# A change to a kernel

A Trainium2 kernel in raw Bass. Each change is traced through the code before it is run; then its result is given, and at the end why.

## The inputs

From the reference program:

~~~python
D_MODEL = 2048
BATCH = 1
SEQ = 256
DEPTH = 1
HEAD_DIM = 64
MIX_WIDTH = D_MODEL
SWA_WIDTH = 3 * MIX_WIDTH // 8
SWA_HEADS = SWA_WIDTH // HEAD_DIM
SWA_KV_HEADS = SWA_HEADS // 3
SWA_GROUP = SWA_HEADS // SWA_KV_HEADS
WINDOW = 128
SWA_BLOCK = 128
REL_BUCKETS = 32
REL_MAX_DIST = 128
GLA_WIDTH = 3 * MIX_WIDTH // 8
GLA_HEADS = 4
GLA_DV = GLA_WIDTH // GLA_HEADS
GLA_DK = GLA_DV // 2
GLA_LOWRANK = 16
GLA_CHUNK = 64
GATE_NORMALIZER = 16.0
GATE_LOG_MIN = -1.0
SB_WIDTH = MIX_WIDTH - SWA_WIDTH - GLA_WIDTH
SB_HEADS = SB_WIDTH // HEAD_DIM
SB_BLOCK = 128
D_FF = 4 * D_MODEL
RMS_EPS = 1e-6
NEG_INF = -1e30
PROJ_SIZES = (
    SWA_WIDTH, SWA_KV_HEADS * HEAD_DIM, SWA_KV_HEADS * HEAD_DIM,
    GLA_HEADS * GLA_DK, GLA_HEADS * GLA_DK, GLA_WIDTH, GLA_WIDTH, GLA_LOWRANK,
    SB_WIDTH, SB_WIDTH, SB_WIDTH,
)
PROJ_WIDTH = sum(PROJ_SIZES)
HEAD_DIM_2 = 128
N_Q_HEADS = 8
N_KV_HEADS = 2
GQA_GROUP = N_Q_HEADS // N_KV_HEADS
ATTN_WIDTH = N_Q_HEADS * HEAD_DIM_2
def setup_inputs(seed=0):
    out = dict(first_inputs(seed))
    for name, value in second_inputs(seed + 1).items():
        if name != "x":
            out[name + "_2"] = value
    return out
def setup_inputs(seed=0):
    import zlib
    import numpy as np
    out = dict(_drawn_inputs(seed))
    spreads = {}
    factors = {'swa_sinks': 4.109,
     'gla_gate_b': 4.218,
     'gla_norm': 3.739,
     'sb_out_norm': 2.838,
     'rel_bias_table_2': 8.0,
     'b_ada_2': 2.762,
     'pre_norm_g_2': 8.0,
     'post_norm_g_2': 8.0,
     'attn_sink_2': 8.0,
     'pool_scale_2': 8.0,
     'b_merge_2': 39.248,
     'swa_out_norm': 2.961}
    for name, (base, spread) in spreads.items():
        noise = np.random.default_rng([zlib.crc32(name.encode()), seed]).standard_normal(out[name].shape)
        drawn = base * np.exp(spread * noise) if base else spread * noise
        out[name] = __import__('jax').numpy.asarray(drawn.astype(out[name].dtype))
    for name, factor in factors.items():
        out[name] = (out[name] * factor).astype(out[name].dtype)
    return out
~~~

## The kernel

This version passes the check below. Parts that the changes do not touch are left out, as marked.

~~~python
import math
from contextlib import ExitStack
import numpy as np
import concourse.bass as bass
from concourse import mybir
from concourse.alu_op_type import AluOpType as ALU
P = 128
D_MODEL = 2048
TOK = 256
NT = TOK // P
KC = D_MODEL // P
NW = 512
D_FF = 4 * D_MODEL
EPS = 1e-6
NEG = -1e30
HD = 64
SWA_HEADS, SWA_KV, SWA_GROUP, SWA_W = 12, 4, 3, 768
GLA_HEADS, GLA_DK, GLA_DV, GLA_RANK, GLA_CHUNK = 4, 96, 192, 16, 64
SB_HEADS, SB_W = 8, 512
Q_HEADS2, KV_HEADS2, HD2 = 8, 2, 128
POOL_SIZES = (2, 4, 8, 16)
PGW = 256
PAD = max(POOL_SIZES) // 2
BUCKETS = 32
WINDOW = 128
TAB = 512
BUCKET_ROWS = BUCKETS + 1
RAW, SPLIT, AHEAD = 8, 4, 3
SUB = 2
WARM_UP = (2, 3, 4)
ADA_W = 3 * D_MODEL // 4
GRP = 32
FOLD = slice(32, 32 + GRP)
ADA_ROWS = 3 * D_MODEL // P
V_MIX, V_MLP, V_PRE, V_GAIN, V_C, V_POOL, V_FIN, V_MER, V_COLS = 0, 16, 32, 48, 64, 80, 88, 104, 136
C_ID, C_TRI, C_REV, C_SUFFIX, C_STRICT, C_NEG, C_ONES, C_CHUNK = range(8)
def constants():
# ... lines 38 to 45 left out
    def buckets(n, exact, span):
        f = np.float32
        ratio = np.log(np.maximum(n, 1).astype(f) / f(exact)).astype(f) / f(math.log(WINDOW / exact))
        large = exact + (ratio * f(span - exact)).astype(np.int32)
        return np.where(n < exact, n, np.minimum(large, span - 1))
# ... lines 51 to 58 left out
    one = np.ascontiguousarray(one.transpose(1, 0, 2))
    edge = np.ones((len(POOL_SIZES), 2, PAD), np.float32)
    for g, w in enumerate(POOL_SIZES):
        for k in range(PAD):
            edge[g, 0, k] = np.float32(w) / np.float32(min(k + w // 2, w))
            edge[g, 1, k] = np.float32(w) / np.float32(min(w // 2 + PAD - k, w))
    return mats, one, edge
SWA_END = SWA_W + 2 * SWA_KV * HD
BLR_AT = SWA_END + 2 * GLA_HEADS * GLA_DK + 2 * GLA_HEADS * GLA_DV
SB_AT = BLR_AT + GLA_RANK
TAIL_AT = SWA_END + 4 * NW
ALL = tuple(range(KC // SUB))
IN_COLS = [(0, NW), (NW, NW), (2 * NW, SWA_END - 2 * NW),
# ... lines 72 to 77 left out
    def block(w, col, n, pairs, lhs, bank, first=True, last=True, turned=0):
        return [(w, P * SUB * p, col, n, lhs, SUB * p, bank, first and k == 0, last and k == len(pairs) - 1, turned)
                for k, p in enumerate(pairs)]
# ... lines 81 to 97 left out
STRAIGHT = straight_subs()
QUARTERS = 4
ADA_OPS = [0, 2, 4, 6, 7, 9, 11, 13, 14, 16, 18, 20, 21, 23, 25, 27, 28, 30, 32, 34, 35, 37, 39, 41, 42, 44, 46, 48,
           49, 51, 53, 55]
ADA_LOADS = [5 + 7 * _v // 2 for _v in range(16)]
MLP_SUBS, MERGE_SUBS = 8 * len(ALL), 3 * len(ALL)
PHASE = {}
# ... lines 105 to 110 left out
SUBS = _at
OUT_AT = 8 * len(IN_COLS)
STAGES = []
def stage(phase, slot, name, P=0, A=0, D=0, G=0):
    STAGES.append((phase, slot, name, dict(P=P, A=A, D=D, G=G)))
# ... lines 116 to 125 left out
stage("P1", 23, "in2", A=1)
for _g, _s in enumerate((24, 30, 36)):
    stage("P1", _s, f"swa_L{_g}", P=1, D=4)
    if _g == 1:
        stage("P1", 31, "in3", A=1)
    stage("P1", _s + 2, f"swa_E{_g}", A=2)
    if _g == 2:
        stage("P1", 39, "sb_T0", P=1, A=1, D=1)
    stage("P1", _s + 4, f"swa_S{_g}", P=1, A=1, D=3)
    if _g == 2:
        stage("P1", 40, "in4", A=1)
    stage("P1", _s + 5, f"swa_V{_g}", P=1, D=1)
stage("P1", 42, "sb_T1", P=1, A=1, D=1)
stage("P1", 43, "sb_Z0", P=1, A=2)
# ... lines 140 to 164 left out
stage("P1", 78, "swa_M", D=1)
stage("P1", 79, "gla_F", P=1, D=1)
stage("P1", 79, "in9", A=1)
stage("P1", 81, "gla_G0", P=1, D=1)
stage("P1", 82, "gla_G1", P=1, D=1)
stage("P1", 84, "gla_G2", P=1, D=1)
stage("P1", 86, "mix_T0", P=4, A=4, D=4)
stage("P1", 87, "in10", A=1)
stage("P1", 88, "mix_T1", P=1, A=1, D=1)
stage("P1", 89, "gla_O", P=1, A=1, G=2)
stage("P1", 90, "gla_R", A=1)
stage("P1", 92, "gla_N", D=1)
stage("P1", 94, "mix_T2", P=3, A=3, D=3)
for _n, _s in enumerate((100, 103, 111, 119)):
    stage("P1", _s, f"out{_n}", D=2)
    stage("P1", min(_s + 2, 119), f"res_T{_n}", P=2, A=2, D=2)
    stage("P1", min(_s + 2, 119), f"out_sq{_n}", A=2)
for _j in range(4):
    stage("P2", 8 * _j + 7, f"up{_j}", A=1, D=1)
    stage("P2", 8 * _j + 8, f"hid{_j}", A=1, D=1)
stage("P2", 34, "mlp_rms", D=3)
for _n in range(4):
    if _n == 3:
        stage("P2", 58, "ada_fold", D=2)
    stage("P2", 39 + 8 * _n, f"down{_n}", A=4, D=4)
stage("P3", -1, "mod", P=1, D=1)
stage("P3", -1, "fin_stat", D=3, G=1)
stage("P3", -1, "h2_T0", P=4, A=4, D=12)
stage("P3", 0, "h2_scale", D=4)
for _k in range(4):
    stage("P3", 2 + _k, f"h2_T{_k + 1}", P=1, A=1, D=2)
stage("P3", 7, "inb0", A=1)
stage("P3", 8, "gate_sum", P=1, D=1)
stage("P3", 9, "gate_row", P=1, D=1)
stage("P3", 10, "x_fin0", D=1)
stage("P3", 12, "x_fin1", D=1)
stage("P3", 15, "inb1", A=1)
stage("P3", 16, "u_pads", G=1)
for _g, _s in enumerate((17, 24, 31, 38)):
    stage("P3", _s, f"win_L{_g}", P=1, D=4)
    if _g in (1, 2):
        stage("P3", _s, f"inb{_g + 1}", A=1)
    stage("P3", _s + 2, f"win_E{_g}", A=2)
    if _g == 3:
        stage("P3", 40, "inb4", A=1)
    stage("P3", _s + 3, f"win_M{_g}", D=3)
    if _g == 3:
        stage("P3", 42, "pool_0", D=3)
    stage("P3", _s + 5, f"win_S{_g}", P=1, A=1, D=1)
    if _g == 3:
        stage("P3", 43, "pool_1", D=4)
    stage("P3", _s + 6, f"win_V{_g}", P=1, D=1)
stage("P3", 45, "pool_2", D=5)
stage("P3", 46, "pool_3", D=6)
stage("P3", 47, "inb5", A=1)
stage("P3", 48, "pool_W", P=1, A=1, D=1)
stage("P3", 50, "ya0", A=1, D=2)
stage("P3", 55, "inb6", A=1)
stage("P3", 57, "ya1", A=1, D=2)
stage("P3", 63, "inb7", A=1)
stage("P3", 65, "yp0", A=1, D=2)
stage("P3", 71, "inb8", A=1)
stage("P3", 71, "yp1", A=1, D=2)
stage("P4", 7, "gate_a", A=1)
stage("P4", 15, "gate_p", A=1)
stage("P4", 19, "br_a", D=1)
stage("P4", 23, "br_p", A=1, D=3)
for _n in range(4):
    stage("P5", 8 * _n + 7, f"o{_n}", A=2, D=1 if _n < 3 else 3)
stage("P5", 31, "fin", D=8, G=1)
def counts():
    total = dict(P=0, A=0, D=0, G=0)
    base, turn, by_slot = {}, {}, {}
    for phase, (_, _, turns) in PHASE.items():
        begin = dict(total)
        for ph, slot, name, steps in STAGES:
            if ph == phase:
                base[name] = (phase, dict(total), steps)
                by_slot.setdefault((phase, slot), []).append(name)
                for e in total:
                    total[e] += steps[e]
        turn[phase] = {e: total[e] - begin[e] if turns else 0 for e in total}
        if turns:
            for e in total:
                total[e] = begin[e] + turns * turn[phase][e]
    return base, turn, by_slot
BASE, TURN, BY_SLOT = counts()
assert [s[:2] for s in STAGES] == sorted([s[:2] for s in STAGES]), "stages in the order of their slots"
def step(e, name, k, turn=None):
    phase, before_, steps = BASE[name]
    assert 0 <= k <= steps[e], (e, name, k)
    n = before_[e] + k
    return n if turn is None else turn * TURN[phase][e] + n
def done(e, name, turn=None):
    return step(e, name, BASE[name][2][e], turn)
def program(nc, t, out):
    f32, f32r = mybir.dt.float32, mybir.dt.float32r
    ACT = mybir.ActivationFunctionType
    AX = mybir.AxisListType
    ctx = ExitStack()
    with ctx:
        def sem(name):
            return ctx.enter_context(nc.semaphore(name))
        KB = 1024
        base = (nc.sbuf_base + 31) // 32 * 32
        room = nc.sbuf_usable_end - base
        ctx.enter_context(nc.sbuf_tensor("fence", [P, room // 4 - 16], f32))
        def put(name, at, shape, dt=f32):
            size = (4 * int(np.prod(shape[1:])) + 31) // 32 * 32
            assert at + size <= room - 64, (name, at, size, room)
            return nc.alloc_sbuf_tensor_at(name, shape, dt, offset=base + at), at + size
# ... lines 276 to 279 left out
        X_AT = at
# ... lines 281 to 292 left out
        AR = at
        Y_AT = (room - 64 - 32 * KB) // 32 * 32
        y_hi, _ = put("Y_hi", Y_AT, [P, KC, TOK], f32r)
        y_lo, _ = put("Y_lo", Y_AT + 16 * KB, [P, KC, TOK], f32r)
        swa, at = put("swa", AR, [P, NT, SWA_END])
        sbp, at = put("sbp", at, [P, NT, 3 * SB_W])
        gla, at = put("gla", at, [P, NT, SB_AT - SWA_END])
        M1_AT = at
        bias1, at = put("bias1", M1_AT, [P, SWA_HEADS, TOK])
        HT_AT = at
        heads_T, at = put("heads_T", HT_AT, [HD, 16, TOK])
        PR_AT = at
        probs, at = put("probs", PR_AT, [P, 1536])
        probs_T, at = put("probs_T", at, [P, 1536])
        soft, at = put("soft", at, [P, 1536])
        assert at <= room - 64, (at, room)
        onehot, _ = put("onehot_sb", PR_AT, [BUCKET_ROWS, 2, TAB])
        rel, _ = put("rel_sb", PR_AT + 4 * KB, [BUCKET_ROWS, SWA_HEADS + Q_HEADS2])
        tab, _ = put("tab_sb", PR_AT + 8 * KB, [SWA_HEADS, 2, TAB])
        GW = GLA_HEADS * GLA_DK
        GV = GLA_HEADS * GLA_DV
        lg, at = put("log_gate", M1_AT, [P, NT, GW])
        e_dec, at = put("e_dec", at, [P, NT, GW])
        e_inv, at = put("e_inv", at, [P, NT, GW])
        e_end, at = put("e_end", at, [P, NT, GW])
        assert at <= HT_AT
        qd_T, at = put("qd_T", HT_AT, [GLA_DK, NT, GLA_HEADS, P])
        ki_T, at = put("ki_T", at, [GLA_DK, NT, GLA_HEADS, P])
        sc_T, at = put("sc_T", at, [P, NT, GLA_HEADS, P])
        blr_T, at = put("blr_T", at, [GLA_RANK + 1, TOK])
        gw, at = put("gw_sb", at, [GLA_RANK + 1, GW])
        dec, at = put("decay", at, [GLA_DK, GLA_HEADS, 2 * NT])
        assert at <= PR_AT
        state, at = put("state", PR_AT, [GLA_DK, 3, GLA_HEADS, GLA_DV])
        k_inv, at = put("k_inv", PR_AT + 9 * KB, [P, NT, GW])
        ada_w, at = put("ada_w", AR, [P, 2, ADA_W])
        hid, at = put("hid", at, [P, NT, NW])
        x_nf, at = put("x_nf", at, [P, NT, NW])
        norm_f, at = put("norm_f", at, [P, D_MODEL])
        acc, at = put("ada_acc", at, [P, ADA_W])
        acc_T, at = put("ada_acc_T", at, [P, ADA_W])
        at = max(at, AR + 48 * KB)
        ada_sum, at = put("ada_sum", at, [P, QUARTERS * ADA_W // GRP])
        gate_T, _ = put("gate_T", at, [KC, P])
        b_ada, at = put("b_ada", at, [ADA_ROWS, P])
        post, at = put("post_gain", at, [KC, P])
        gate_v, at = put("gate_v", at, [P, KC])
        row, at = put("gate_row", at, [P, D_MODEL])
        assert at <= Y_AT, (at, Y_AT)
        y_n, _ = put("y_n", X_AT, [P, NT, D_MODEL])
        tmp_T, _ = put("tmp_T", X_AT + 16 * KB, [P, 4, NW])
        bias2, at2 = put("bias2", X_AT, [P, NT, Q_HEADS2, TOK])
        q2_T, at2 = put("q2_T", at2, [P, Q_HEADS2, TOK])
        k2_T, at2 = put("k2_T", at2, [P, KV_HEADS2, TOK])
        probs2, at2 = put("probs2", at2, [P, 4, TOK])
        w_grp, at3 = put("w_grp", X_AT, [P, 4, 2, PGW])
        pl_T, at3 = put("pl_T", at3, [P, 8, TOK])
        assert at2 <= X_AT + 32 * KB
        ya, at = put("ya", AR, [P, Q_HEADS2, TOK])
        v2, at = put("v2", at, [P, NT, KV_HEADS2 * P])
        probs2_T, at = put("probs2_T", AR + 12 * KB, [P, 4, 2, P])
        ga, at = put("ga", at, [P, 8, TOK])
        yp, _ = put("yp", at, [P, 8, TOK])
        u, at = put("u", at, [P, 8, PAD + TOK + PAD])
        gp, at = put("gp", at, [P, 8, TOK])
        sums, at = put("window_sums", at, [P, 2, 2, PAD + TOK + PAD])
        assert at <= AR + 48 * KB
        pool_edge, _ = put("pool_edge", AR + 10 * KB, [P, 4, 2, PAD])
        sig, _ = put("sig", AR, [P, 2, 4, TOK])
        m_hi, at = put("M_hi", AR + 16 * KB, [P, KC, TOK], f32r)
        m_lo, at = put("M_lo", at, [P, KC, TOK], f32r)
        o_sb, _ = put("o_sb", AR, [P, NT, D_MODEL])
        sq, _ = put("sq", X_AT, [P, NT, NW])
        G = ctx.enter_context(nc.psum_tensor("G", [P, 2, NT, NW], f32))
        S = ctx.enter_context(nc.psum_tensor("S", [P, 4, NW], f32))
        gate_row = nc.dram_tensor("gate_scratch", (KC, P), f32, kind="Internal").ap()
        scratch = nc.dram_tensor("bias_scratch", (SWA_HEADS + Q_HEADS2, TAB), f32, kind="Internal").ap()
        ident = mats[:, C_ID, :]
        OPER = {"X": (x_hi, x_lo), "Y": (y_hi, y_lo), "M": (m_hi, m_lo)}
        raw_in = [sem(f"raw_in{k}") for k in range(RAW)]
        hi_ready = sem("hi_ready")
        lo_ready = sem("lo_ready")
        used = sem("used")
        pe_side, act_side, dve_side, pool_side = (sem(n) for n in ("pe_side", "act_side", "dve_side", "pool_side"))
        SIDE = dict(P=pe_side, A=act_side, D=dve_side, G=pool_side)
        x_in = [sem(f"x_in{k}") for k in range(4)]
        ident_in, vecs_in, gate_out, gate_in = (sem(n) for n in ("ident_in", "vecs_in", "gate_out", "gate_in"))
        const_in, gate_w_in, table_in, tab_out, bias1_in, bias2_in = (sem(n) for n in (
            "const_in", "gate_w_in", "table_in", "tab_out", "bias1_in", "bias2_in"))
        b_ada_in, norm_f_in, post_in, pool_in, grp_in = (sem(n) for n in (
            "b_ada_in", "norm_f_in", "post_in", "pool_in", "grp_in"))
        ada_in = [sem(f"ada_in{k}") for k in range(2)]
        ada_free = sem("ada_free")
        c_ready, setup = sem("c_ready"), sem("setup")
        out_done = sem("out_done")
        zeros_ready = sem("zeros_ready")
        def enter(eng, name, turn=None):
            phase, before_, _ = BASE[name]
            for e in "PADG":
                if before_[e]:
                    n = before_[e]
                    eng.wait_ge(SIDE[e], n if turn is None else turn * TURN[phase][e] + n)
        def walk(eng, main, stages, ahead, first, unrolled=()):
            for phase, (at0, n, turns) in PHASE.items():
# ... lines 397 to 419 left out
        def count(s, loop, k=0):
            return s + k if loop is None else loop[0] * loop[1] + s + k
        def x_chunks(name):
            k = int(name[-1])
            return list(range(4 * k, 4 * k + 4))
        def mix_chunks(name):
            return {"0": [0, 1, 2, 3, 4, 5, 12, 13], "1": [14, 15], "2": list(range(6, 12))}[name[-1]]
        def last_chunks(name):
            k = int(name[-1])
            return list(range(8)) if k == 0 else [2 * k + 6, 2 * k + 7]
        def chunked(tile):
            return tile[:, :, :].rearrange("p a (c q) -> p (a c) q", q=TOK)
        block = ctx.enter_context(nc.Block())
        def width(s):
            a0, n0, _ = PHASE["P1"]
            return STRAIGHT["P1"][s][3] if s < a0 + n0 else NW
        @block.sync
        def _(sp):
            def load(s, loop, w, row0, col, n):
                if s >= RAW:
                    sp.wait_ge(lo_ready, count(s, loop, 1 - RAW))
                k = s % RAW
                sp.dma_start(raw[:, k, :, 0:n], w[row0:row0 + P * SUB, col].rearrange("(c p) n -> p c n", p=P)
                             ).then_inc(raw_in[k], 16)
            def load_dyn(s, loop, w, row0, col):
                sp.wait_ge(lo_ready, count(s, loop, 1 - RAW))
                k = s % RAW
                sp.dma_start(raw[:, k, :, :], w[row0, col].rearrange("(c p) n -> p c n", p=P)
                             ).then_inc(raw_in[k], 16)
            def load_x(k):
                sp.dma_start(x[:, :, NW * k:NW * (k + 1)], t["x"][:, NW * k:NW * (k + 1)]
                             .rearrange("(t p) n -> p t n", p=P)).then_inc(x_in[k], 16)
            def straight(phase):
                at0 = PHASE[phase][0]
                for s, (w, row0, col, n, *_r) in enumerate(STRAIGHT[phase]):
                    if phase == "P1" and s in (1, 3, 5):
                        load_x((s + 1) // 2)
                    load(at0 + s, None, t[w], row0, slice(col, col + n), n)
# ... lines 458 to 491 left out
        def _(pe):
            def swap(out_, in_):
                return nc.tensor.transpose(out_, in_, ident)
# ... lines 495 to 524 left out
            def warm_up(n):
                for _ in range(n):
                    nc.tensor.matmul(S[:, 3, :], soft[:, 0:P], soft[:, 0:NW], start=True, stop=True)
            waits = {}
            def need(phase, s, e, value):
                waits.setdefault((phase, s), []).append((SIDE[e], value))
# ... lines 531 to 602 left out
            def turn_chunks(name, src, chunks, i=None, gain=None):
                enter(pe, name.replace("res_T", "out"), i)
                for k in range(len(chunks) // 2):
                    if name.startswith("res_T"):
# ... lines 607 to 617 left out
            def fold(out_, c0, n):
                nc.tensor.matmul(out_, b_ada[:, :], mats[0:ADA_ROWS, C_ID, c0:c0 + n], start=True, stop=False,
                                 skip_group_check=True)
                sums = ada_sum[:, 4 * c0:4 * (c0 + n)].rearrange("p (c q) -> p q c", q=P // GRP)
                for q in range(P // GRP):
                    ins = nc.tensor.matmul(out_[GRP * q:GRP * (q + 1), :], mats[:, C_CHUNK, FOLD], sums[:, q, :],
                                           start=False, stop=True, skip_group_check=True)
                ins.then_inc(pe_side, 1)
            def cols(tile, at=0):
                return lambda c: (lambda tt: tile[:, tt, P * (c - at):P * (c - at + 1)])
            def stages(name, i):
# ... lines 629 to 646 left out
                if name == "mod":
# ... lines 648 to 653 left out
                    return
                enter(pe, name, i)
                if name == "bias_tab":
                    pe.wait_ge(table_in, 48)
# ... lines 658 to 768 left out
                                               gla[r, tt, GW + GLA_DK * h:GW + GLA_DK * (h + 1)],
                                               gla[r, tt, v:v + GLA_DV], start=True, stop=True)
                    ins.then_inc(pe_side, 1)
                elif name == "gla_O":
                    for tt in range(NT):
                        for h in range(GLA_HEADS):
                            v = 2 * GW + GLA_DV * h
                            c_ = slice(GLA_DV * (h % 2), GLA_DV * (h % 2 + 1))
                            b_ = 2 * tt + h // 2
                            inter = [n for n in (2 * tt, 2 * tt + 1) if n > 0]
                            nc.tensor.matmul(S[:, b_, c_], sc_T[:, tt, h, :], gla[:, tt, v:v + GLA_DV],
                                             start=True, stop=False, skip_group_check=True)
                            for n in inter:
                                r = slice(GLA_CHUNK * (n % 2), GLA_CHUNK * (n % 2 + 1))
                                ins = nc.tensor.matmul(S[r, b_, c_], qd_T[:, tt, h, r], state[:, n - 1, h, :],
                                                       start=False, stop=True, skip_group_check=True)
                    ins.then_inc(pe_side, 1)
                elif name == "gate_sum":
                    fold(S[:, 0, 0:KC], 2 * KC, KC)
                elif name == "gate_row":
                    swap(S[0:KC, 1, 0:P], gate_v[:, :]).then_inc(pe_side, 1)
                elif name[:5] == "win_L":
                    g = int(name[-1])
                    tt, h0 = g % 2, 4 * (g // 2)
                    for k in range(4):
                        ins = nc.tensor.matmul(S[:, k // 2, TOK * (k % 2):TOK * (k % 2 + 1)],
                                               q2_T[:, h0 + k, P * tt:P * (tt + 1)], k2_T[:, (h0 + k) // 4, :],
                                               start=True, stop=True)
                    ins.then_inc(pe_side, 1)
                elif name[:5] == "win_S":
                    for k in range(4):
                        for kt in range(2):
                            ins = swap(S[:, k // 2, TOK * (k % 2) + P * kt:TOK * (k % 2) + P * (kt + 1)],
                                       probs2[:, k, P * kt:P * (kt + 1)])
                    ins.then_inc(pe_side, 1)
                elif name[:5] == "win_V":
                    g = int(name[-1])
                    for kt in range(2):
                        ins = nc.tensor.matmul(S[:, 2, :], v2[:, kt, P * (g // 2):P * (g // 2 + 1)], probs2_T[:, :, kt, :],
                                               start=kt == 0, stop=kt == 1)
                    ins.then_inc(pe_side, 1)
                elif name == "pool_W":
                    pe.wait_ge(grp_in, 16)
                    for k in range(8):
                        for c in range(2):
                            ins = nc.tensor.matmul(S[:, k // 2, TOK * (k % 2):TOK * (k % 2 + 1)],
                                                   w_grp[:, k // 2, c, P * (k % 2):P * (k % 2 + 1)],
                                                   pl_T[:, 2 * (k // 2) + c, :], start=c == 0, stop=c == 1)
                    ins.then_inc(pe_side, 1)
                else:
                    raise AssertionError(name)
            pe.wait_ge(zeros_ready, 1)
            warm_up(WARM_UP[0])
            walk(pe, main, stages, 0, 0, unrolled=("P2",))
        @block.scalar
        def _(act):
            def main(s, loop, slot, *_r):
                k = s % RAW
                n = width(s)
                v = 16 * (s // RAW + 1)
                act.wait_ge(raw_in[k], v if loop is None else loop[0] * (16 * loop[1] // RAW) + v)
                if s >= SPLIT:
                    act.wait_ge(used, count(s, loop, 1 - SPLIT))
                nc.scalar.activation(w_hi[:, s % SPLIT, :, 0:n], raw[:, k, :, 0:n], ACT.Copy).then_inc(hi_ready, 1)
            def halves(name, dst, chunks, i=None, gain=None):
                enter(act, name, i)
                if name == "x_T0":
                    act.wait_ge(vecs_in, 16)
                for k in range(len(chunks) // 2):
                    act.wait_ge(pe_side, step("P", name, k + 1, i))
                    c = chunks[2 * k]
                    if name in ("mix_T0", "mix_T1"):
                        act.wait_ge(used, OUT_AT - len(ALL) + c // SUB + 1)
                    src = S[:, k % 4, :].rearrange("p (c q) -> p c q", c=2)
                    if gain is None:
                        nc.scalar.activation(dst[:, c:c + 2, :], src, ACT.Copy).then_inc(act_side, 1)
                    else:
                        for d in range(2):
                            ins = nc.scalar.activation(dst[:, c + d, :], src[:, d, :], ACT.Copy,
                                                       scale=vecs[:, gain + c + d:gain + c + d + 1])
                        ins.then_inc(act_side, 1)
            def mean_square(name, tile, n, col):
                flat = S[:, :, :].rearrange("p a b -> p (a b)")
                for tt in range(NT):
                    if tt:
                        act.wait_ge(act_side, step("A", name, tt))
                    nc.scalar.activation(flat[:, 0:n], tile(tt), ACT.Square, scale=n ** -0.5,
                                         accum_out=stat[:, col + tt:col + tt + 1]).then_inc(act_side, 1)
            def stages(name, i):
                if not BASE[name][2]["A"]:
                    return
                if name.startswith("x_T"):
                    return halves(name, x_hi, x_chunks(name), gain=V_MIX)
                if name.startswith("mix_T"):
                    return halves(name, x_hi, mix_chunks(name), gain=V_GAIN)
# ... lines 864 to 866 left out
                if name.startswith("h2_T"):
                    enter(act, name)
                    chunks = last_chunks(name)
                    if name == "h2_T0":
# ... lines 871 to 879 left out
                    return
                enter(act, name, i)
                if name == "x_stat":
                    nc.scalar.activation(cs[:, :], vecs[:, V_C:V_C + KC], ACT.Silu).then_inc(c_ready, 1)
# ... lines 884 to 888 left out
                elif name[:3] == "inb":
# ... lines 890 to 899 left out
                    elif b < 5:
                        ins = nc.scalar.activation(u[:, 4 * (b - 3):4 * (b - 2), PAD:PAD + TOK], both, ACT.Copy)
                    else:
                        gate, c = (ga, b - 5) if b < 7 else (gp, b - 7)
# ... lines 904 to 1015 left out
                elif name[:5] == "win_S":
                    act.wait_ge(pe_side, done("P", name))
                    nc.scalar.activation(probs2_T[:, 0:2, :, :], S[:, 0, :].rearrange("p (h k q) -> p h k q", h=2, k=2),
                                         ACT.Copy).then_inc(act_side, 1)
                elif name == "pool_W":
                    act.wait_ge(pe_side, done("P", name))
                    nc.scalar.activation(yp[:, 0:4, :], S[:, 0:2, :].rearrange("p a (c q) -> p (a c) q", q=TOK),
# ... lines 1023 to 1050 left out
        def _(dve):
            def main(s, loop, slot, phase=None, i=None, local=None):
                k, n = s % RAW, width(s)
                dve.wait_ge(hi_ready, count(s, loop, 1))
                nc.vector.tensor_tensor(w_lo[:, s % SPLIT, :, 0:n], raw[:, k, :, 0:n], w_hi[:, s % SPLIT, :, 0:n],
                                        ALU.subtract).then_inc(lo_ready, 1)
                if phase == "P2" and local in ADA_OPS:
                    v, hf = ADA_OPS.index(local) // 2, ADA_OPS.index(local) % 2
# ... lines 1059 to 1067 left out
            def halves(name, hi, lo, chunks, i=None, gain=None):
                enter(dve, name, i)
                if name == "x_T0":
                    dve.wait_ge(vecs_in, 16)
                for k in range(len(chunks) // 2):
# ... lines 1073 to 1075 left out
                    if gain is None:
                        nc.vector.tensor_tensor(lo[:, c:c + 2, :], src, hi[:, c:c + 2, :],
                                                ALU.subtract).then_inc(dve_side, 1)
                    else:
                        for d in range(2):
                            ins = nc.vector.scalar_tensor_tensor(
                                lo[:, c + d, :], src[:, d, :], vecs[:, gain + c + d:gain + c + d + 1],
                                hi[:, c + d, :], ALU.mult, ALU.subtract)
                        ins.then_inc(dve_side, 1)
            def rms_sum():
                nc.vector.tensor_reduce(stat[:, 56:58], stat[:, 48:56].rearrange("p (t n) -> p t n", t=2), axis=AX.X,
                                        op=ALU.add).then_inc(dve_side, 1)
                dve.wait_ge(dve_side, step("D", "o3", 1))
                nc.vector.tensor_scalar(stat[:, 58:60], stat[:, 56:58], EPS, None, ALU.add).then_inc(dve_side, 1)
            def wide(ap, n):
                return ap.unsqueeze(2).broadcast_to([ap.shape[0], ap.shape[1], n])
            def softmax_max(name, score, bias, nh, sink0, scale):
                src, dst = score
                nc.vector.scalar_tensor_tensor(dst, src, scale, bias, ALU.mult, ALU.add).then_inc(dve_side, 1)
                dve.wait_ge(dve_side, step("D", name, 1))
                nc.vector.tensor_reduce(small[:, 0:nh], dst, axis=AX.X, op=ALU.max).then_inc(dve_side, 1)
                dve.wait_ge(dve_side, step("D", name, 2))
                nc.vector.scalar_tensor_tensor(small[:, 12:12 + nh], small[:, 0:nh], -1.0, nsinks[:, sink0:sink0 + nh],
                                               ALU.mult, ALU.min).then_inc(dve_side, 1)
                dve.wait_ge(dve_side, step("D", name, 3))
                nc.vector.tensor_tensor(small[:, 24:24 + nh], sinks[:, sink0:sink0 + nh], small[:, 12:12 + nh],
                                        ALU.add).then_inc(dve_side, 1)
            def softmax_sum(name, nh):
                first_step = 1 if name[:5] == "win_M" else 2
                nc.vector.tensor_tensor(small[:, 60:60 + nh], small[:, 36:36 + nh], small[:, 48:48 + nh],
                                        ALU.add).then_inc(dve_side, 1)
                dve.wait_ge(dve_side, step("D", name, first_step))
                nc.vector.reciprocal(small[:, 72:72 + nh], small[:, 60:60 + nh]).then_inc(dve_side, 1)
            def stages(name, i):
# ... lines 1110 to 1124 left out
                if name in ("h2_T0", "h2_scale"):
                    enter(dve, name)
                    for n in range(4):
                        first_col = TOK * n + D_MODEL // 2 * (name == "h2_scale")
# ... lines 1129 to 1132 left out
                if name.startswith("h2_T"):
                    at_ = 4 if name == "h2_T0" else 0
                    enter(dve, name)
                    for k in range(len(last_chunks(name)) // 2):
                        dve.wait_ge(act_side, step("A", name, k + 1))
# ... lines 1138 to 1141 left out
                        nc.vector.tensor_tensor(y_lo[:, c:c + 2, :], whole, y_hi[:, c:c + 2, :],
                                                ALU.subtract).then_inc(dve_side, 1)
                if name[:3] == "h2_":
                    return
                if name == "fin_stat":
                    dve.wait_ge(act_side, done("A", "down3", QUARTERS - 1))
                else:
                    enter(dve, name, i)
                if name in ("swa_T0", "swa_T1", "sb_T0", "sb_T1"):
                    dve.wait_ge(pe_side, done("P", name))
# ... lines 1152 to 1191 left out
                elif name[:4] == "sb_S":
                    dve.wait_ge(pe_side, done("P", name))
                    nc.vector.tensor_tensor(probs[:, :], probs[:, :], S[:, 0:3, :].rearrange("p a b -> p (a b)"),
                                            ALU.subtract).then_inc(dve_side, 1)
                    dve.wait_ge(dve_side, step("D", name, 1))
                    neg = mats[:, C_NEG, :].unsqueeze(1).broadcast_to([P, 4, P])
# ... lines 1198 to 1205 left out
                elif name == "gla_K":
                    nc.vector.scalar_tensor_tensor(lg[:, :, :], S[:, 1:3, 0:GW], 0.0, e_end[:, :, :], ALU.min, ALU.subtract
                                                   ).then_inc(dve_side, 1)
                    dve.wait_ge(dve_side, step("D", name, 1))
# ... lines 1210 to 1257 left out
                elif name[:3] == "hid":
                    b = int(name[3:])
                    dve.wait_ge(act_side, done("A", name, i))
                    nc.vector.tensor_tensor(x_lo[:, 4 * b:4 * b + 4, :], chunked(hid), x_hi[:, 4 * b:4 * b + 4, :],
                                            ALU.subtract).then_inc(dve_side, 1)
                elif name == "mlp_rms":
                    nc.vector.tensor_reduce(stat[:, 40:42], stat[:, 32:40].rearrange("p (t n) -> p t n", t=2), axis=AX.X,
# ... lines 1265 to 1305 left out
                elif name == "gate_sum":
                    dve.wait_ge(pe_side, done("P", name))
                    nc.vector.tensor_copy(gate_v[:, :], S[:, 0, 0:KC]).then_inc(dve_side, 1)
                elif name == "gate_row":
                    dve.wait_ge(pe_side, done("P", name))
                    dve.wait_ge(post_in, 16)
                    nc.vector.tensor_tensor(gate_T[:, :], S[0:KC, 1, 0:P], post[:, :], ALU.mult).then_inc(dve_side, 1)
                elif name[:5] == "win_L":
                    g = int(name[-1])
                    dve.wait_ge(pe_side, done("P", name))
                    if g == 0:
                        dve.wait_ge(bias2_in, 32)
                    h0 = 4 * (g // 2)
                    softmax_max(name, (S[:, 0:2, :].rearrange("p a (h k) -> p (a h) k", h=2), probs2[:, :, :]),
                                bias2[:, g % 2, h0:h0 + 4, ::-1], 4, SWA_HEADS + h0, HD2 ** -0.5)
                elif name[:5] == "win_S":
                    dve.wait_ge(pe_side, done("P", name))
                    nc.vector.tensor_copy(probs2_T[:, 2:4, :, :], S[:, 1, :].rearrange("p (h k q) -> p h k q", h=2, k=2)
                                          ).then_inc(dve_side, 1)
                elif name[:5] == "win_M":
                    softmax_sum(name, 4)
                    dve.wait_ge(dve_side, step("D", name, 2))
                    for k in range(4):
                        ins = nc.vector.tensor_scalar(probs2[:, k, :], probs2[:, k, :], small[:, 72 + k:73 + k], None, ALU.mult)
                    ins.then_inc(dve_side, 1)
                elif name[:5] == "win_V":
                    g = int(name[-1])
                    dve.wait_ge(pe_side, done("P", name))
                    nc.vector.tensor_copy(ya[:, 4 * (g // 2):4 * (g // 2) + 4, P * (g % 2):P * (g % 2 + 1)],
                                          S[:, 2, :].rearrange("p (h q) -> p h q", h=4)).then_inc(dve_side, 1)
                elif name in ("pool_0", "pool_1", "pool_2", "pool_3"):
                    g = int(name[-1])
                    here = u[:, 2 * g:2 * g + 2, :]
                    if g == 0:
                        dve.wait_ge(pool_in, 16)
                    for k in range(g + 1):
                        lo, hi = (1, 2 * PAD + TOK) if k == 0 else (2 ** k, 2 * PAD + TOK + 1 - 2 ** k)
                        back, on = (1, 0) if k == 0 else (2 ** (k - 1), 2 ** (k - 1))
                        from_ = here if k == 0 else sums[:, (k - 1) % 2, :, :]
                        nc.vector.tensor_tensor(sums[:, k % 2, :, lo:hi], from_[:, :, lo - back:hi - back],
                                                from_[:, :, lo + on:hi + on], ALU.add).then_inc(dve_side, 1)
                        dve.wait_ge(dve_side, step("D", name, k + 1))
                    total = sums[:, g % 2, :, PAD:PAD + TOK]
                    ends = total.rearrange("p c (e q) -> p c e q", q=PAD)[:, :, ::TOK // PAD - 1, :]
                    gain = pool_edge[:, g:g + 1, :, :].broadcast_to([P, 2, 2, PAD])
                    nc.vector.tensor_tensor(ends, ends, gain, ALU.mult).then_inc(dve_side, 1)
                    dve.wait_ge(dve_side, step("D", name, g + 2))
                    nc.vector.scalar_tensor_tensor(pl_T[:, 2 * g:2 * g + 2, :], total, 1.0 / POOL_SIZES[g],
                                                   here[:, :, PAD:PAD + TOK], ALU.mult, ALU.subtract).then_inc(dve_side, 1)
                elif name == "pool_W":
                    dve.wait_ge(pe_side, done("P", name))
                    nc.vector.tensor_copy(yp[:, 4:8, :], S[:, 2:4, :].rearrange("p a (c q) -> p (a c) q", q=TOK)).then_inc(dve_side, 1)
                elif name[:2] in ("ya", "yp"):
                    n, c = 4 * int(name[-1]), 8 * (name[1] == "p")
                    y, gate = (yp, gp) if c else (ya, ga)
                    if c:
                        for k in range(n, n + 4):
                            ins = nc.vector.scalar_tensor_tensor(y[:, k, :], y[:, k, :], vecs[:, V_POOL + k:V_POOL + k + 1],
                                                                 gate[:, k, :], ALU.mult, ALU.mult)
                    else:
                        ins = nc.vector.tensor_tensor(y[:, n:n + 4, :], y[:, n:n + 4, :], gate[:, n:n + 4, :], ALU.mult)
                    ins.then_inc(dve_side, 1)
                    dve.wait_ge(act_side, done("A", name))
                    nc.vector.tensor_tensor(x_lo[:, c + n:c + n + 4, :], y[:, n:n + 4, :], x_hi[:, c + n:c + n + 4, :],
                                            ALU.subtract).then_inc(dve_side, 1)
                elif name == "br_a":
                    dve.wait_ge(used, count(PHASE["P4"][0], (i, MERGE_SUBS), 20))
                    nc.vector.tensor_tensor(sig[:, 0, :, :], G[:, 0, :, :].rearrange("p a (c q) -> p (a c) q", q=TOK),
                                            sig[:, 0, :, :], ALU.mult).then_inc(dve_side, 1)
                elif name == "br_p":
                    dve.wait_ge(used, count(PHASE["P4"][0], (i, MERGE_SUBS), 24))
                    nc.vector.tensor_tensor(sig[:, 1, :, :], G[:, 1, :, :].rearrange("p a (c q) -> p (a c) q", q=TOK),
                                            sig[:, 1, :, :], ALU.mult).then_inc(dve_side, 1)
                    dve.wait_ge(dve_side, step("D", name, 1, i))
                    nc.vector.tensor_tensor(sig[:, 0, :, :], sig[:, 0, :, :], sig[:, 1, :, :], ALU.add).then_inc(dve_side, 1)
                    dve.wait_ge(act_side, done("A", name, i))
                    nc.vector.tensor_tensor(m_lo[:, bass.ds(i * 4, 4), :], sig[:, 0, :, :], m_hi[:, bass.ds(i * 4, 4), :],
                                            ALU.subtract).then_inc(dve_side, 1)
                elif name[0] == "o":
                    n = int(name[1:])
                    dve.wait_ge(used, PHASE["P5"][0] + 8 * (n + 1))
                    if n == 0:
                        dve.wait_ge(gate_in, 16)
                    c = slice(NW * n, NW * (n + 1))
                    for tt in range(NT):
                        dve.wait_ge(act_side, step("A", name, tt + 1))
                        if n == 3 and tt == 1:
                            rms_sum()
                        ins = nc.vector.tensor_tensor(o_sb[:, tt, c], G[:, n % 2, tt, :], row[:, c], ALU.mult)
                    ins.then_inc(dve_side, 1)
                elif name == "fin":
                    dve.wait_ge(pool_side, done("G", name))
                    for n in range(4):
                        c = slice(NW * n, NW * (n + 1))
                        for tt in range(NT):
                            nc.vector.scalar_tensor_tensor(o_sb[:, tt, c], o_sb[:, tt, c], stat[:, 58 + tt:59 + tt],
# ... lines 1402 to 1407 left out
        def _(pool):
            def one_over_rms(name, src, dst, n, k0=0):
                nc.gpsimd.tensor_scalar(stat[:, dst:dst + n], stat[:, src:src + n], EPS, None, ALU.add).then_inc(pool_side, 1)
                pool.wait_ge(pool_side, step("G", name, k0 + 1))
                nc.gpsimd.tensor_tensor(stat[:, dst:dst + n], stat[:, dst:dst + n], half[:, 0:n], ALU.pow).then_inc(pool_side, 1)
            def load(dst, src, arrived):
                pool.dma_start(dst, src).then_inc(arrived, 16)
            def skewed(at_, heads):
                ap = scratch[:, :]
                return bass.AP(tensor=ap.tensor, offset=at_, ap=[[1, P], [TAB, heads], [1, TOK]])
            nc.gpsimd.memset(half[:, :], -0.5)
            nc.gpsimd.memset(rel[:, :], NEG).then_inc(setup, 1)
            pool.wait_ge(setup, 1)
            load(onehot[:, :, :], t["onehot"], table_in)
            load(rel[0:BUCKETS, 0:SWA_HEADS], t["rel_bias"], table_in)
            load(rel[0:BUCKETS, SWA_HEADS:], t["rel_bias_table_2"], table_in)
            pool.wait_ge(x_in[2], 16)
            load(mats[:, C_TRI:, :], t["mats"][:, C_TRI:, :], const_in)
            load(sinks[:, 0:SWA_HEADS], t["swa_sinks"].partition_broadcast(P), const_in)
            load(sinks[:, SWA_HEADS:], t["attn_sink_2"].partition_broadcast(P), const_in)
            pool.wait_ge(act_side, done("A", "bias_tab"))
            load(scratch[0:SWA_HEADS, :], tab[:, 0, :], tab_out)
            load(scratch[SWA_HEADS:, :], tab[0:Q_HEADS2, 1, :], tab_out)
            pool.wait_ge(tab_out, 32)
            load(bias1[:, :, :], skewed(P, SWA_HEADS), bias1_in)
            enter(pool, "x_stat")
            pool.wait_ge(act_side, done("A", "x_stat"))
            one_over_rms("x_stat", 0, 2, 2)
            enter(pool, "gla_ones")
            nc.gpsimd.memset(blr_T[:, :], 1.0).then_inc(pool_side, 1)
            load(gw[0:GLA_RANK, :], t["gla_gate_w"], gate_w_in)
            load(gw[GLA_RANK:GLA_RANK + 1, :], t["gla_gate_b"], gate_w_in)
            enter(pool, "sb_N")
            pool.wait_ge(act_side, done("A", "sb_N"))
            one_over_rms("sb_N", 8, 10, 2)
            enter(pool, "swa_N")
            pool.wait_ge(act_side, done("A", "swa_N"))
            one_over_rms("swa_N", 4, 6, 2)
            enter(pool, "gla_O")
            pool.wait_ge(act_side, done("A", "gla_O"))
            one_over_rms("gla_O", 16, 24, 8)
            enter(pool, "out1")
            pool.sem_inc(ada_free, 3)
            load(b_ada[:, :], t["b_ada_2"].rearrange("a (c p) -> (a c) p", p=P), b_ada_in)
            load(post[:, :], t["post_norm_g_2"].rearrange("(c p) -> c p", p=P), post_in)
            load(norm_f[:, :], t["norm_final"].partition_broadcast(P), norm_f_in)
            pool.wait_ge(dve_side, done("D", "fin_stat"))
            nc.gpsimd.tensor_tensor(stat[:, 84:88], stat[:, 84:88], half[:, 0:4], ALU.pow).then_inc(pool_side, 1)
            enter(pool, "inb0")
            for tt in range(NT):
                load(bias2[:, tt, :, :], skewed(SWA_HEADS * TAB + P * tt, Q_HEADS2), bias2_in)
            load(pool_edge[:, :, :, :], t["pool_m"].partition_broadcast(P), pool_in)
            pool.wait_ge(dve_side, done("D", "gate_row"))
            load(gate_row[:, :], gate_T[:, :], gate_out)
            pool.wait_ge(gate_out, 16)
            load(row[:, :], gate_row.rearrange("c p -> (c p)").partition_broadcast(P), gate_in)
            enter(pool, "u_pads")
            nc.gpsimd.memset(u[:, :, 0:PAD], 0.0)
            nc.gpsimd.memset(u[:, :, PAD + TOK:], 0.0).then_inc(pool_side, 1)
            enter(pool, "pool_0")
            load(w_grp[:, :, :, :], t["w_pool_group_2"].rearrange("g (c p) n -> p g c n", p=P), grp_in)
            pool.wait_ge(dve_side, step("D", "o3", 2))
            nc.gpsimd.tensor_tensor(stat[:, 58:60], stat[:, 58:60], half[:, 0:2], ALU.pow).then_inc(pool_side, 1)
WEIGHTS = ("w_in", "w_out", "w_mlp_in", "w_mlp_out", "w_ada_2", "w_in_2", "w_merge_2", "w_branch_attn_2",
           "w_branch_pool_2", "w_out_2", "w_pool_group_2", "gla_gate_w")
def kernel(**inputs):
    import concourse.bacc as bacc
    from concourse.bass_utils import run_bass_kernel_spmd
    a = {k: np.asarray(v) for k, v in inputs.items()}
    def by_feature(v):
        return v.reshape(-1, P).T
    gains = np.concatenate([a["swa_out_norm"][0]] + [a["gla_norm"][0]] * GLA_HEADS + [a["sb_out_norm"][0]])
    mats, onehot, pool_m = constants()
    arrays = {k: a[k][0] for k in WEIGHTS}
    arrays.update(
        x=a["x"][0], mats=mats, onehot=onehot, pool_m=pool_m,
        vecs=np.concatenate([by_feature(v) for v in (a["norm_mix"], a["norm_mlp"], a["pre_norm_g_2"], gains, a["c_2"],
                                                     a["pool_scale_2"], a["norm_final"], a["b_merge_2"])], 1),
        rel_bias=a["rel_bias"], rel_bias_table_2=a["rel_bias_table_2"], swa_sinks=a["swa_sinks"][0],
        attn_sink_2=a["attn_sink_2"][0], gla_gate_b=a["gla_gate_b"], b_ada_2=a["b_ada_2"],
        norm_final=a["norm_final"], post_norm_g_2=a["post_norm_g_2"][0])
    arrays = {k: np.ascontiguousarray(v) for k, v in arrays.items()}
    nc = bacc.Bacc("TRN2", target_bir_lowering=False, num_devices=1)
    t = {k: nc.dram_tensor(f"in_{k}", v.shape, mybir.dt.from_np(v.dtype), kind="ExternalInput").ap()
         for k, v in arrays.items()}
    out = nc.dram_tensor("out", (TOK, D_MODEL), mybir.dt.float32, kind="ExternalOutput").ap()
    program(nc, t, out)
    r = run_bass_kernel_spmd(nc, [{f"in_{k}": v for k, v in arrays.items()}], core_ids=[0])
    return r.results[0]["out"].reshape(1, TOK, D_MODEL)
~~~

## The check

Each version is built for the chip and then run in the instruction-level simulator with its race detector on. The run must end, and the outputs must be finite and agree with the reference within bounds. A version can fail by a data race, a semaphore race, a deadlock, NaN or inf, wrong values, a read of memory that it has not written, or a refusal by the build. The simulator fills memory that was never written with NaN and refuses most reads of bytes that still belong to an earlier tile. The race detector takes semaphore waits and drains, with what follows from them, as order. Queue order serves between TensorE's matmuls and transposes, except in the row-tile case below; on another engine it does not order a compute instruction's write after an earlier compute instruction's read, whatever the distance. It also counts as data races, when nothing orders them, two engines on one PSUM bank and 32-partition quadrant, reads included; two matmuls from different row tiles of one tiling mode into one bank and quadrant; and two Pool instructions in which different Q7 cores both read or both write the same 16 partitions, the cores being counted from each operand's start partition. A wait on an engine's compute instruction covers its earlier compute instructions. Most reads of SBUF or PSUM bytes last written under another tensor's name are refused, padding included.

## Change 1, to the kernel above

~~~diff
--- before.py
+++ after.py
@@ -209,16 +209,17 @@
         stage("P3", 40, "inb4", A=1)
     stage("P3", _s + 3, f"win_M{_g}", D=3)
     if _g == 3:
-        stage("P3", 42, "pool_0", D=3)
+        stage("P3", 42, "pool_2", D=5)
+    if _g == 2:
+        stage("P3", 35, "pool_0", D=3)
     stage("P3", _s + 5, f"win_S{_g}", P=1, A=1, D=1)
-    if _g == 3:
-        stage("P3", 43, "pool_1", D=4)
     stage("P3", _s + 6, f"win_V{_g}", P=1, D=1)
-stage("P3", 45, "pool_2", D=5)
+    if _g == 2:
+        stage("P3", 37, "pool_1", D=4)
 stage("P3", 46, "pool_3", D=6)
 stage("P3", 47, "inb5", A=1)
-stage("P3", 48, "pool_W", P=1, A=1, D=1)
 stage("P3", 50, "ya0", A=1, D=2)
+stage("P3", 53, "pool_W", P=1, A=1, D=1)
 stage("P3", 55, "inb6", A=1)
 stage("P3", 57, "ya1", A=1, D=2)
 stage("P3", 63, "inb7", A=1)
@@ -345,8 +346,7 @@
         q2_T, at2 = put("q2_T", at2, [P, Q_HEADS2, TOK])
         k2_T, at2 = put("k2_T", at2, [P, KV_HEADS2, TOK])
         probs2, at2 = put("probs2", at2, [P, 4, TOK])
-        w_grp, at3 = put("w_grp", X_AT, [P, 4, 2, PGW])
-        pl_T, at3 = put("pl_T", at3, [P, 8, TOK])
+        w_grp, _ = put("w_grp", X_AT + 16 * KB, [P, 4, 2, PGW])
         assert at2 <= X_AT + 32 * KB
         ya, at = put("ya", AR, [P, Q_HEADS2, TOK])
         v2, at = put("v2", at, [P, NT, KV_HEADS2 * P])
@@ -813,7 +813,7 @@
                         for c in range(2):
                             ins = nc.tensor.matmul(S[:, k // 2, TOK * (k % 2):TOK * (k % 2 + 1)],
                                                    w_grp[:, k // 2, c, P * (k % 2):P * (k % 2 + 1)],
-                                                   pl_T[:, 2 * (k // 2) + c, :], start=c == 0, stop=c == 1)
+                                                   u[:, 2 * (k // 2) + c, PAD:PAD + TOK], start=c == 0, stop=c == 1)
                     ins.then_inc(pe_side, 1)
                 else:
                     raise AssertionError(name)
@@ -1350,8 +1350,9 @@
                     gain = pool_edge[:, g:g + 1, :, :].broadcast_to([P, 2, 2, PAD])
                     nc.vector.tensor_tensor(ends, ends, gain, ALU.mult).then_inc(dve_side, 1)
                     dve.wait_ge(dve_side, step("D", name, g + 2))
-                    nc.vector.scalar_tensor_tensor(pl_T[:, 2 * g:2 * g + 2, :], total, 1.0 / POOL_SIZES[g],
-                                                   here[:, :, PAD:PAD + TOK], ALU.mult, ALU.subtract).then_inc(dve_side, 1)
+                    mid = here[:, :, PAD:PAD + TOK]
+                    nc.vector.scalar_tensor_tensor(mid, total, 1.0 / POOL_SIZES[g], mid,
+                                                   ALU.mult, ALU.subtract).then_inc(dve_side, 1)
                 elif name == "pool_W":
                     dve.wait_ge(pe_side, done("P", name))
                     nc.vector.tensor_copy(yp[:, 4:8, :], S[:, 2:4, :].rearrange("p a (c q) -> p (a c) q", q=TOK)).then_inc(dve_side, 1)
@@ -1464,7 +1465,7 @@
             enter(pool, "u_pads")
             nc.gpsimd.memset(u[:, :, 0:PAD], 0.0)
             nc.gpsimd.memset(u[:, :, PAD + TOK:], 0.0).then_inc(pool_side, 1)
-            enter(pool, "pool_0")
+            enter(pool, "pool_2")
             load(w_grp[:, :, :, :], t["w_pool_group_2"].rearrange("g (c p) n -> p g c n", p=P), grp_in)
             pool.wait_ge(dve_side, step("D", "o3", 2))
             nc.gpsimd.tensor_tensor(stat[:, 58:60], stat[:, 58:60], half[:, 0:2], ALU.pow).then_inc(pool_side, 1)
~~~

### Trace

1. Hunks in the diff's order.
 - Stage table: pool_0 moves to slot 35, pool_1 to 37, pool_2 to 42. pool_3 stays at 46, and pool_W moves from 48 to 53, so it now comes after ya0 (50).
 - Layout: `pl_T` is gone, and `w_grp` moves from X_AT to X_AT + 16 KB.
 - PE pool_W: the moving operand becomes the middle of `u`; banks are S 0..3 as before.
 - DVE pool stages: the last instruction writes back into `u` in place.
 - Pool queue: the `w_grp` load waits with `enter(pool, "pool_2")`.

2. Is the stage order still accepted by the sorting assertion? For g=2 (_s=31): win_L2 31, inb3 31, win_E2 33, win_M2 34, pool_0 35, win_S2 36, win_V2 37, pool_1 37. For g=3: win_L3 38, win_E3 40, inb4 40, win_M3 41, pool_2 42, win_S3 43, win_V3 44. Then pool_3 46, inb5 47, ya0 50, pool_W 53, inb6 55. These are sorted, so the assertion holds. `counts()` recomputes every base from this list, and the step counts per name are unchanged: D=3, 4, 5, 6 are g+1 adds plus two.

3. Do the earlier pool stages find their inputs? The branch `b < 5` writes `u[:, 4 * (b - 3):4 * (b - 2), PAD:PAD + TOK]`. So inb3 writes chunks 0..3 and inb4 writes chunks 4..7. pool_0 reads chunks 0,1 and pool_1 reads 2,3. Both enter after slot 31's A count. pool_2 reads 4,5 and enters after inb4 at slot 40; pool_3 reads 6,7. The pads come from u_pads (slot 16), whose G count each `enter` waits for. `pool_in` is waited on at g == 0, still the first pool stage. All inputs are present.

4. Is the in-place write safe? In pool_0, the k=0 add reads `here` and writes sums[0], followed by `dve.wait_ge(dve_side, step("D", name, k + 1))`. The ends multiply is also waited for, with g + 2 = 2. The final instruction then reads `mid` and writes `mid` at identical addresses. For g=3 the adds run k=0..3, each waited for, then the multiply is step 5 and the wait is 5. Two SBUF inputs and an SBUF output on VectorE are legal. The next pool stage rewrites `sums` only after `enter`, which waits for the previous stage's full D count. win_S2 and win_V2 lie between and do not touch `sums`. This part is ordered.

5. Are `u` and `yp` a problem, since both start at the same offset? Offsets from AR: ya 0..8 KB, v2 8..10, probs2_T 12..16, ga 16..24, yp 24..32, u 24..32.5, gp 32.5..40.5, sums 40.5..44.75. pool_W's matmuls now read `u`, and its two copies write `yp` over it. ACT and DVE both wait for `done("P", name)`, the increment on the last of the 16 matmuls, and matmuls complete in program order. The writes to `yp` therefore follow every read of `u`. The operand is fp32 and unit step, starting 32 bytes into a row, so it is legal. No later stage reads `u`.

6. Whose bytes does `w_grp` now take? Its size is 4*2*256*4 = 8192 bytes, at X_AT + 16..24 KB. bias2 is 16 KB at X_AT, so q2_T (8*256*4 = 8 KB) is exactly at +16..24 KB. The last reader of q2_T is win_L3 on PE at slot 38. `enter(pool, "pool_2")` waits for P counts before slot 42, which include win_L3. The load against q2_T is ordered.

7. Who else writes X_AT + 16..24 KB between the load and pool_W? ya0 at slot 50 writes `x_lo[:, c + n:c + n + 4, :]` with c=0, n=0, so x_lo chunks 0..3, subtracting `x_hi[:, 0:4, :]`, which ACT's ya0 produces. Where do x_hi and x_lo lie? Their `put` lines are among the omitted ones (281 to 292), just after `X_AT = at`. Printed facts bound the answer, in the following step.

8. Sizes from their uses: x_hi and x_lo hold KC=16 chunks of 256 fp32, 16 KB each. Other tiles before AR: raw 8*2*512*4 = 32 KB, w_hi and w_lo 16 KB each, x 16 KB, mats 4 KB, together 84 KB. P1 tiles from AR on: swa 10, sbp 12, gla about 18.1, bias1 12, heads_T 16, three probs tiles 18, about 86 KB. That sums to 170 KB. The Trainium skill gives roughly 208 KB usable per partition, leaving about 38 KB. A 32 KB window at X_AT reused by bias2, q2_T, k2_T and probs2 (30 KB) and a separate 32 KB x_hi/x_lo pair would need 64 KB, which does not fit. The residual `x` is still needed by x_fin0 at slot 10, after bias2's load may begin at slot 7, so the window is not `x`. The 32 KB window is the x_hi/x_lo pair. Whichever half is first, ya0 writes chunks 0..3 of both, so one of them covers X_AT + 16..20 KB, the first half of `w_grp` (groups 0 and 1).

9. Is ya0's write ordered with the `w_grp` load? The load increments `grp_in`. The only wait on it is `pe.wait_ge(grp_in, 16)` inside pool_W on PE. ACT and DVE entering ya0 wait for side counts of slots up to 47; the DMA contributes to none of these. Formerly pool_W preceded ya0, so ya0's `enter` on P covered PE's wait on `grp_in`, and the matmuls' reads too. With pool_W at 53 that chain is gone. The DMA write of `w_grp` and ya0's write of the same bytes are unordered: a data race.

10. What follows later? pool_W enters after ya0's A and D counts, then reads `w_grp[:, 0..1]`. If the DMA landed first, those bytes were last written under x_hi or x_lo, which would be refused, and x chunks 0..3 feed P4. If the DMA landed later, it damages the ya0 operand. Both come at or after the unordered pair of writes.

11. Other faults: S banks are unaffected at slot 53, since win_V3 is done and ya0 uses no PSUM. pool_W waits only for earlier stages, so no cycle arises. Space shrinks.

12. Forecast: the unordered writes by the `w_grp` DMA and by ya0 into X_AT + 16..20 KB exist on every schedule and are met at slot 50. The foreign-name read at slot 53 ranks second. The one unprinted fact is the exact x_hi/x_lo placement, pinned by the byte budget. A data race is forecast.

Verdict before the run: it fails with a data race (chance of passing: 5 in 100).

### Result

The version failed with a data race.

~~~text
RaceCondition: Single-core race (core 0)
WRITE(X_lo_54) without proper synchronization with prior op WRITE(w_grp_108) that updates grp_in to 16, but this WRITE only waited on grp_in >= 0. The prior op is SDMA packets on SWDGE queue 0 (qPoolDynamic) engines 0,1,2,3,4,5,6,7,8,9,10,11,12,13,14,15 (#19 on engine 0).
Prior Instruction I-15781 :  PL DMACopy wait:S[pool_side]>=11 out=[dt.float32@w_grp_108_set:[[2048, 128], [256, 8], [1, 256]]] in=[dt.float32@in_w_pool_group_2_set:[[256, 128], [32768, 8], [1, 256]]] queue=qPoolDynamic mode=Copy oob_is_err=True cce_op=AluOpType.bypass single_packet=False ant_dge_precooked=False  update:S[grp_in]+=16
Current Instruction I-15365 : DVE TensorTensor wait:S[act_side]>=204 out=[dt.float32r@X_lo_54_set:[[4096, 128], [1, 1024]]] in=[dt.float32@ya_109_set:[[2048, 128], [1, 1024]], dt.float32r@X_hi_53_set:[[4096, 128], [1, 1024]]] op=AluOpType.subtract  update:S[dve_side]++1
~~~

## Trying a fix

Steps 7 to 9 found it: the write to `X_lo_54` is ya0's `x_lo[:, 0:4, :]`, 1024 elements; the prior write is the `w_grp_108` load, whose `grp_in` of 16 only pool_W awaits, now after ya0. A repair needs 8 KB free from pool_2 through pool_W: bias2's second half, X_AT + 8 KB.

~~~diff
--- before.py
+++ after.py
@@ -347,5 +347,5 @@
         k2_T, at2 = put("k2_T", at2, [P, KV_HEADS2, TOK])
         probs2, at2 = put("probs2", at2, [P, 4, TOK])
-        w_grp, _ = put("w_grp", X_AT + 16 * KB, [P, 4, 2, PGW])
+        w_grp, _ = put("w_grp", X_AT + 8 * KB, [P, 4, 2, PGW])
         assert at2 <= X_AT + 32 * KB
         ya, at = put("ya", AR, [P, Q_HEADS2, TOK])
~~~

At X_AT + 8 to 16 KB, `w_grp` replaces `bias2[:, 1]`, last read by win_L3 on DVE, which `enter(pool, "pool_2")` covers. These bytes are likely chunks 8 to 15 of `x_hi`, written only by yp0 and yp1, whose `enter` follows pool_W and so its `grp_in` wait. ya0 and ya1 touch chunks 0 to 7. Counts stay as they are. The remaining risk is the unprinted placement, or a second fault around `u` hidden by the first; a pass is likely. Chance of passing: 89 in 100.

The patched version passed the check.

The run confirms the forecast (the patched version was not run on a chip). The patch cures the fault: it parts the two writes' bytes and adds no waits. Only the placement at 16 KB is given up; the reordered stages, the in-place pooling and the load at pool_2 stay. The forecast's placement of `x_hi`, and its view of who writes it, guess at left-out lines, as its "likely" says. Its "written only by yp0 and yp1" can hold only from the `w_grp` load on: in P1 the stages x_T2, x_T3 and mix_T0 to mix_T2 also write those chunks, before `bias2` takes the bytes.

## Why change 1 failed

The rule is the check's: two unordered writes to the same bytes are a race. The Trainium skill's page on DMA says only the full completion count shows that data landed. Before the change pool_W stood at 48, and its P count passed that order on to ya0's `enter`. A chip would be harmed: either the load damages `x_lo`, or pool_W multiplies by `x_lo` values in place of weights (not run).

The trace in hindsight. The forecast before the first run was right. Step 9 decided it and holds: among the printed lines pool_W alone waits on `grp_in`, and the message names exactly that pair of writes. Step 8 rested on the left-out `put` lines, inferring the `x_hi`/`x_lo` window from a byte budget (84 + 86 KB of about 208), and took the use of `x` in x_fin0 from left-out code. The failing run bears out that `x_lo` shares bytes with `w_grp`. The second fault, in steps 10 and 12, pool_W reading bytes last written under another name, was not reached. The patched version does not have it, since ya0 does not write bytes 8..16 KB of the window.

To carry over. When a stage holding the only wait on a DMA's semaphore is moved behind another stage, check whether that other stage reads or writes the DMA's destination, under its own name or as bytes of an aliased tensor. It must neither rely on the lost wait nor overwrite data still to be read.
